# A change to a kernel

A Trainium2 kernel in raw Bass for eight cores. Each change is traced through the code before it is run; then its result is given, and at the end why.

## The inputs

From the reference program:

~~~python
D_MODEL = 1024
BATCH = 32
SEQ = 2048
DEPTH = 1
CHUNK = 64
RET_HEADS = 4
RET_HEAD_DIM = 128
RET_WIDTH = RET_HEADS * RET_HEAD_DIM
ROPE_BASE = 10000.0
SG_BLOCK = 128
SG_GROUPS = 4
SG_DIM = 128
SG_WIDTH = SG_GROUPS * SG_DIM
MIX_WIDTH = RET_WIDTH + SG_WIDTH
IN_SPLITS = (RET_WIDTH, RET_WIDTH, RET_WIDTH, RET_WIDTH, SG_WIDTH, SG_WIDTH)
IN_WIDTH = sum(IN_SPLITS)
D_FF = 4 * D_MODEL
PLE_DIM = 256
EPS = 1e-6
kernel_name = "hybrid_retention_gmlp_streaming_layer"
def setup_inputs(seed: int = 0) -> dict:
    key = jax.random.key(seed)
    ks = jax.random.split(key, 20)
    f32 = jnp.float32
    nrm = lambda k, shape, scale: jax.random.normal(k, shape, f32) * scale
    gain = lambda k, shape: 1.0 + 0.01 * jax.random.normal(k, shape, f32)
    return {
        "x": jax.random.normal(ks[0], (BATCH, SEQ, D_MODEL), f32),
        "p": jax.random.normal(ks[1], (DEPTH, BATCH, SEQ, PLE_DIM), f32),
        "g_mix": gain(ks[2], (DEPTH, D_MODEL)),
        "w_in": nrm(ks[3], (DEPTH, D_MODEL, IN_WIDTH), D_MODEL ** -0.5),
        "ret_norm_g": gain(ks[4], (DEPTH, RET_WIDTH)),
        "sg_norm_g": gain(ks[5], (DEPTH, SG_WIDTH)),
        "w_s": nrm(ks[6], (DEPTH, SG_GROUPS, SG_BLOCK, SG_BLOCK), SG_BLOCK ** -0.5),
        "b_s": gain(ks[7], (DEPTH, SG_GROUPS, SG_BLOCK)),
        "w_out": nrm(ks[8], (DEPTH, MIX_WIDTH, D_MODEL), MIX_WIDTH ** -0.5),
        "g_ffn": gain(ks[9], (DEPTH, D_MODEL)),
        "w_ff1": nrm(ks[10], (DEPTH, D_MODEL, D_FF), D_MODEL ** -0.5),
        "w_ff2": nrm(ks[11], (DEPTH, D_FF, D_MODEL), D_FF ** -0.5),
        "g_ple": gain(ks[12], (DEPTH, D_MODEL)),
        "w_ple_gate": nrm(ks[13], (DEPTH, D_MODEL, D_MODEL), D_MODEL ** -0.5),
        "w_ple": nrm(ks[14], (DEPTH, PLE_DIM, D_MODEL), PLE_DIM ** -0.5),
        "g_final": gain(ks[15], (D_MODEL,)),
    }
~~~

## The kernel

This version passes the check below. Parts that the changes do not touch are left out, as marked.

~~~python
import contextlib
import heapq
import numpy as np
import concourse.bass as bass
import concourse.mybir as mybir
from concourse.bass_utils import run_bass_kernel_spmd
F32 = mybir.dt.float32
BF16 = mybir.dt.bfloat16
AF = mybir.ActivationFunctionType
ALU = mybir.AluOpType
D = 1024
SEQ = 2048
TT = 512
NB = 4
EPS = 1e-6
N_CORES = 8
SEQ_PER_CORE = 4
TPS = SEQ // TT
# ... lines 19 to 26 left out
for _i in range(2):
    GAIN["wg%d" % _i] = 16
class Buf:
    __slots__ = ("pool", "seq", "slot", "left", "end", "writers", "readers", "ops")
    def __init__(self, pool):
        self.pool = pool
        self.slot = None
        self.left = 0
        self.end = 0.0
        self.writers = {}
        self.readers = {}
class Pool:
    def __init__(self, name, n, ordered=True):
        self.name, self.n, self.ordered = name, n, ordered
        self.next = 0
        self.free = [(0.0, i) for i in range(n)]
        self.bufs = []
        self.window = None
        self.lowest = 0
        self.taken = set()
class Op:
# ... lines 48 to 54 stand in the diff
        self.pools = {}
    def pool(self, name, n, ordered=True):
        self.pools[name] = Pool(name, n, ordered)
    def buf(self, pool):
        b = Buf(pool)
        b.seq = None
        return b
    def add(self, alts, reads=(), writes=(), vt=0.0, dma=None, nbytes=0, lock=(), margin=0.0):
        op = Op()
        op.alts = {e: d for e, (d, f) in alts.items()}
        op.fns = {e: f for e, (d, f) in alts.items()}
        op.eng = op.fn = None
        op.reads, op.writes, op.vt = list(reads), list(writes), vt
        op.dma, op.nbytes, op.lock, op.margin = dma, nbytes, lock, margin
        op.idx = len(self.ops)
        op.users, op.done = [], False
        deps = {}
        bufs = {}
        for b, s in op.reads:
            w = b.writers.get(s)
            if w is not None:
                deps[w.idx] = w
            bufs[id(b)] = b
        for b, s in op.writes:
            w = b.writers.get(s)
            if w is not None:
                deps[w.idx] = w
            for r in b.readers.get(s, ()):
                deps[r.idx] = r
            bufs[id(b)] = b
        for b, s in op.reads:
            b.readers.setdefault(s, []).append(op)
        for b, s in op.writes:
            b.writers[s] = op
            b.readers[s] = []
        deps.pop(op.idx, None)
        op.deps = list(deps.values())
        op.nwait = len(op.deps)
        for d in op.deps:
            d.users.append(op)
        op.bufs = [b for b in bufs.values() if b.pool is not None]
        for b in op.bufs:
            if b.seq is None:
                b.seq = (op.vt, op.idx)
                self.pools[b.pool].bufs.append(b)
            b.left += 1
        self.ops.append(op)
        return op
# ... lines 103 to 216 left out
class Tracker:
# ... lines 218 to 226 left out
        st = self.phys.get(k)
# ... lines 228 to 240 left out
    def add(self, op):
        eng, dma = op.eng, op.dma
# ... lines 243 to 355 left out
MM = 0.2160
MS = 0.056
def t_dve(n, mode=1):
    return (n / mode + 150) / 960.0
def t_act(n):
    return 0.19 + n / 1200.0
T512 = 0.62
A512P = 0.69
P512 = 1.29
TINY = 0.17
TILE = 190.0
KN_NSLOT = dict(ring=5, TG=4, x=15, hT=16, qk=8, v=6, ktok=2, PT=2, y=2, sq=2, pT=1,
                rot=1, rel=3, rsB=4, scr=7, st=14, hl=2, rT=2, psum=8, Sbf=2)
C_GAIN, C_RET, C_SG, C_FIN, C_KD, C_EPSQ, C_DEC, C_W = 0, 24, 28, 32, 40, 44, 48, 52
def build(nseq):
    NT = nseq * TPS
    nc = bass.Bass("TRN2", target_bir_lowering=False, dynamic_dma_scratch_size=64)
    def din(name, shape, dt=F32):
        return nc.dram_tensor(name, list(shape), dt, kind="ExternalInput").ap()
    xT_d = din("xT", [NT, 128, 8, TT])
    pT_d = din("pT", [NT, 128, 2, TT])
# ... lines 377 to 385 left out
    out_d = nc.dram_tensor("out", [NT, 128, 8, TT], F32, kind="ExternalOutput").ap()
# ... lines 387 to 393 left out
    def sb(name, shape, dt):
        return es.enter_context(nc.sbuf_tensor(name, list(shape), dt))
    with es:
        T = {}
# ... lines 398 to 407 left out
        T["pT"] = sb("pTs", [128, N["pT"], 2, TT], BF16)
# ... lines 409 to 411 left out
        T["scr"] = sb("scr", [128, N["scr"], 512], F32)
        T["st"] = sb("st", [128, N["st"], 40], F32)
        T["hl"] = sb("hl", [128, N["hl"], 12], BF16)
        T["rT"] = sb("rT", [12, N["rT"], 128], BF16)
        T["Sbf"] = sb("Sbf", [128, N["Sbf"], 512], BF16)
        wple = sb("wple_s", [128, 2, D], BF16)
        Sst = sb("Sst", [128, 512], F32)
        ident = sb("ident", [128, 128], BF16)
        sel = sb("sel", [12, 512], BF16)
        ones = sb("ones", [128, 1], BF16)
        cs = sb("cs_s", [128, C_W], F32)
# ... lines 423 to 425 left out
        NEGH = sb("NEGH", [128, 4], F32)
        psum = es.enter_context(nc.psum_tensor("ps", [128, 8, 512], F32))
        def ap(b):
            return T[b.pool][:, b.slot]
        def ps(b):
            return psum[:, b.slot, :]
        def psb(b):
            return psum[:, b.slot, :].bitcast(BF16)
        def stc(b, i, n=1):
            return T["st"][:, b.slot, i:i + n]
        C = {}
        def const(name):
            C[name] = g.buf(None)
            return (C[name], 0)
        def c(name):
            return (C[name], 0)
        def csc(i, n=1):
            return cs[:, i:i + n]
        def dma(out, in_, reads, writes, vt, key, nbytes, q="sp", margin=0.0):
            g.add({q: (0.1, lambda e: e.dma_start(out=out(), in_=in_()))}, reads, writes, vt, dma=key, nbytes=nbytes,
# ... lines 446 to 455 stand in the diff
        sI = g.buf("x")
        dma(lambda: ap(sI)[:, 0, 0:128], lambda: ident_d[:, :], [], [(sI, 0)], -98.91, lambda: ("x2", sI.slot), 65536)
        dma(lambda: ap(sI)[0:12, 1, :], lambda: sel_d[:, :], [], [(sI, 1)], -98.91, lambda: ("x3", sI.slot), 16384)
        g.add({"dve": (0.2, lambda e: e.tensor_copy(out=ident[:, :], in_=ap(sI)[:, 0, 0:128]))},
              [(sI, 0)], [const("ident")], V0)
        g.add({"dve": (0.3, lambda e: e.tensor_copy(out=sel[:, :], in_=ap(sI)[0:12, 1, :]))},
              [(sI, 1)], [const("sel")], V0)
        g.add({"pool": (0.3, lambda e: e.memset(NEGH[:, :], -0.5))}, [], [const("NEGH")], V0)
        g.add({"pool": (0.3, lambda e: e.memset(ones[:, :], 1.0))}, [], [const("ones")], V0)
        g.add({"dve": (TINY, lambda e: e.tensor_scalar(out=csc(C_RET, 4), in0=csc(C_RET, 4), scalar1=0.5 * 128.0 ** 0.5, scalar2=None,
                                                      op0=ALU.mult))}, [c("cs")], [const("reth")], V0 + 1)
# ... lines 467 to 469 left out
        dma(lambda: ap(sW).rearrange("p a b -> p (a b)")[:, 0:640], lambda: wm_d[:, :], [], [(sW, 0), (sW, 1)], 14.0,
            lambda: ("x2", sW.slot), 327680)
        g.add({"dve": (0.7, lambda e: e.tensor_tensor(
            out=wsTb[:, :].rearrange("p (g i) -> p g i", g=4),
            in0=ap(sW)[:, 0, :].rearrange("p (g i) -> p g i", g=4),
            in1=ap(sW)[:, 1:2, 0:128].to_broadcast([128, 4, 128]), op=ALU.mult))},
            [(sW, 0), (sW, 1)], [const("wsTb")], 20.0)
        wb_buf = {}
        def UB(b):
            return [(b, k) for k in range(8)]
# ... lines 480 to 485 left out
        def load_unit(name, vt, wbvt=30.0, late=0.0):
# ... lines 487 to 489 left out
            if name not in wb_buf:
                wb_buf[name] = g.buf(None)
                for i in range(4):
# ... lines 493 to 495 left out
                    if name == "v":
                        mu = g.buf("st")
                        v8 = lambda s=s: ap(s).rearrange("p a (h d) -> p (a h) d", h=4)
                        g.add({"dve": (1.25, lambda e, v8=v8, mu=mu: e.reduce_sum(out=stc(mu, 0, 8), in_=v8(),
                                                                                axis=mybir.AxisListType.X))},
                              [(s, 0), (s, 1)], [(mu, 0)], vt + 1)
                        g.add({"dve": (TINY, lambda e, mu=mu: e.tensor_scalar(
                            out=stc(mu, 8, 8), in0=stc(mu, 0, 8), scalar1=1.0 / 128.0, scalar2=None, op0=ALU.mult))},
                            [(mu, 0)], [(mu, 1)], vt + 1)
                        g.add({"pool": (2.45, lambda e, v8=v8, mu=mu: e.tensor_tensor(
                            out=v8(), in0=v8(), in1=stc(mu, 8, 8)[:, :, None].to_broadcast([128, 8, 128]),
                            op=ALU.subtract))},
                            [(mu, 1), (s, 0), (s, 1)], [(s, 0), (s, 1)], vt + 1, lock=("pool",))
                    sc = unit_scale(name, 2 * i)
                    if sc is not None:
                        for j in range(2):
                            kc = 2 * i + j
                            col, cn = unit_scale(name, kc)
                            def o_(kc=kc):
                                return ap(b)[:, kc, :]
                            def i_(s=s, j=j):
                                return ap(s)[:, j, :]
                            g.add(both(512,
# ... lines 519 to 533 stand in the diff
                dma(lambda: ap(b).rearrange("p k n -> p (k n)"), lambda: wb_d[u], [(wb_buf[name], 0)], UB(b),
                    vt, lambda: (ring, b.slot), 1048576)
            return b
        for kc in range(2):
            s = g.buf("x")
            dma(lambda s=s: ap(s).rearrange("p a b -> p (a b)"), lambda kc=kc: wple_d[:, kc, :], [], [(s, 0), (s, 1)],
                TILE * 1.6, lambda s=s: ("xl", s.slot), 524288)
            g.add(both(1024, lambda e, s=s, kc=kc: e.tensor_scalar(
                out=wple[:, kc, :], in0=ap(s).rearrange("p a b -> p (a b)"), scalar1=0.5, scalar2=None, op0=ALU.mult),
                lambda e, s=s, kc=kc: e.activation(out=wple[:, kc, :], in_=ap(s).rearrange("p a b -> p (a b)"),
                                                   func=AF.Copy, scale=0.5)),
                  [(s, 0), (s, 1)], [const("wple%d" % kc)], TILE * 1.6 + 1, lock=("dve",))
        Sst_b = g.buf(None)
        prev = {"Sbf": None}
        def mmgroup(out, lhs, rhs, n, start=0, total=None):
            total = n if total is None else total
# ... lines 550 to 554 left out
            return {"pe": (n * MM, fn)}
        def transposes(outb, srcf, n):
            def fn(e):
                r = None
                for k in range(n):
                    r = e.transpose(out=psb(outb)[:, k * 128:(k + 1) * 128], in_=srcf(k), identity=ident[:, :])
                return r
            return {"pe": (n * MS, fn)}
        X = {}
        def xk(t, k):
            return ap(X[t][k // 2])[:, k % 2, :]
        def xr(t, k):
            return (X[t][k // 2], k % 2)
        def load_x(t, vt):
            X[t] = [g.buf("x") for _ in range(4)]
            for j in range(4):
# ... lines 571 to 612 stand in the diff
                                                              op=ALU.mult))}, [(st, "rs")], [(st, "d")], vt)
                g.add({"dve": (TINY + .02, lambda e: e.tensor_tensor(
                    out=stc(st, 16, 16).rearrange("p (b h) -> p b h", b=4),
                    in0=stc(st, 8, 4)[:, :, None].to_broadcast([128, 4, 4]),
                    in1=csc(C_KD, 4)[:, None, :].to_broadcast([128, 4, 4]), op=ALU.mult))},
                    [(st, "d"), c("cs")], [(st, "r2")], vt)
# ... lines 619 to 655 stand in the diff
        class Cell:
            def __init__(self, v, sc):
                self.v, self.sc = v, sc
            def adv(self, us):
                self.v += us * self.sc
        class Mixer:
            pass
        def m_prep(t, vx, vn):
            m = Mixer()
            m.t, m.tp = t, t % TPS
            load_x(t, vx)
            m.n1 = cast(t, vn)
            m.st, m.rb = norm(t, 0, vn)
            m.A1 = [(m.n1, j) for j in range(4)]
            m.qp = "hT" if t == 1 else "qk"
            m.vp = "hT" if t == 1 else "v"
            m.qk, m.V, m.KT, m.PT, m.GS, m.YR, m.SVN = {}, {}, {}, {}, {}, {}, {}
            return m
        def m_rot(m, vt):
            m.rot = g.buf("x" if m.t == 1 else "rot")
            dma(lambda: ap(m.rot).rearrange("p a b -> p (a b)"), lambda: ROT_d[m.tp].rearrange("p a b -> p (a b)"), [],
                [(m.rot, 0)], vt, lambda: ("xl" if m.t == 1 else "rl", m.rot.slot), 524288)
        def m_qk(m, u, base, vt):
# ... lines 679 to 687 left out
            for h in range(4):
# ... lines 689 to 694 left out
                m1, m2 = g.buf("scr"), g.buf("scr")
# ... lines 696 to 713 left out
                fad = lambda e, m1=m1, m2=m2, o=o: e.tensor_tensor(out=ap(o), in0=ap(m1), in1=ap(m2), op=ALU.add)
                g.add({"pool": (P512, fad), "dve": (0.78, fad)}, [(m1, 0), (m2, 0), (m2, 1)], [(o, 0)], vt.v,
                      lock=("pool", "dve"))
# ... lines 717 to 733 left out
        def m_X2(m, b, vt):
# ... lines 735 to 745 left out
            p2 = g.buf("psum")
# ... lines 747 to 753 left out
            o2 = m.PT[b] = g.buf("PT")
# ... lines 755 to 764 left out
        def m_Y(m, b, vt):
# ... lines 766 to 772 left out
            def pv(e):
                r = None
                for h in range(4):
                    hs = slice(h * 128, (h + 1) * 128)
# ... lines 777 to 781 left out
            if not last:
                bu = g.buf("psum")
                def upd(e):
                    r = None
                    for h in range(4):
                        hs = slice(h * 128, (h + 1) * 128)
# ... lines 788 to 793 left out
                else:
                    fd = lambda e: e.tensor_tensor(
                        out=Sst[:, :].rearrange("p (h d) -> p h d", h=4), in0=Sst[:, :].rearrange("p (h d) -> p h d", h=4),
                        in1=csc(C_DEC, 4)[:, :, None].to_broadcast([128, 4, 128]), op=ALU.mult)
                    g.add({"pool": (P512, fd), "dve": (T512 + .1, fd)}, [(Sst_b, 0), c("cs")], [(Sst_b, 0)], vt.v,
                          lock=("pool", "dve"))
                    g.add({"dve": (T512, lambda e: e.tensor_tensor(out=Sst[:, :], in0=Sst[:, :], in1=ps(bu), op=ALU.add))},
                          [(bu, 0), (Sst_b, 0)], [(Sst_b, 0)], vt.v)
                nb = prev["Sbf"] = g.buf("Sbf")
# ... lines 803 to 807 left out
            def ssq(e):
                r = None
                for h in range(4):
                    hs = slice(h * 128, (h + 1) * 128)
# ... lines 812 to 829 left out
        def m_yT(m, b, vt):
# ... lines 831 to 833 left out
            o_ = lambda: ap(ym)[:, 0:4, b * 128:(b + 1) * 128]
            i_ = lambda: psb(p)[:, 0:512].rearrange("p (k n) -> p k n", k=4)
# ... lines 836 to 838 left out
        def m_ret(m, u, vt):
# ... lines 840 to 842 left out
            for b in range(NB):
# ... lines 844 to 846 left out
                if b + 2 < NB:
# ... lines 848 to 850 left out
                vt.adv(8 * MM)
            m_yT(m, NB - 1, vt)
        def m_sv(m, u, vt):
            for b in range(NB):
                p = tok_mm(m, u, b, vt)
                svg, s3 = g.buf("scr"), g.buf("st")
                g.add({"act": (A512P, lambda e, p=p, svg=svg, b=b: e.activation(
                    out=ap(svg), in_=ps(p), func=AF.Gelu_apprx_tanh, scale=stc(m.st, 4 + b)))},
                      [(p, 0), (m.st, "rs")], [(svg, 0)], vt.v)
                g.add({"dve": (T512, lambda e, s3=s3, svg=svg: e.bn_stats(out=stc(s3, 0, 6), in_=ap(svg)))},
                      [(svg, 0)], [(s3, "s6")], vt.v)
                g.add({"dve": (0.18, lambda e, s3=s3: e.bn_aggr(out=stc(s3, 6, 2), in_=stc(s3, 0, 6)))},
                      [(s3, "s6")], [(s3, "mv")], vt.v)
                g.add({"dve": (TINY, lambda e, s3=s3: e.tensor_scalar(out=stc(s3, 8), in0=stc(s3, 7), scalar1=EPS,
                                                                    scalar2=None, op0=ALU.add))},
                      [(s3, "mv")], [(s3, "a")], vt.v)
# ... lines 867 to 876 stand in the diff
            for k in range(4):
                ks = slice(k * 128, (k + 1) * 128)
                p = g.buf("psum")
                g.add(mmgroup(lambda p=p: ps(p), lambda kc, ks=ks: ap(u)[:, kc, ks],
                              lambda kc: ap(n1)[:, kc, :], 8), UB(u) + m.A1, [(p, 0)], vt.v)
                ug = g.buf("scr")
                g.add({"dve": (T512, lambda e, p=p, ug=ug: e.tensor_tensor(out=ap(ug), in0=ps(p), in1=ap(m.rb), op=ALU.mult))},
                      [(p, 0), (m.rb, 0)], [(ug, 0)], vt.v)
                g.add({"act": (t_act(512), lambda e, ug=ug: e.activation(out=ap(ug), in_=ap(ug), func=AF.Gelu_apprx_tanh))},
                      [(ug, 0)], [(ug, 0)], vt.v)
                vt.adv(8 * MM)
                p2 = g.buf("psum")
                def sg(e, p2=p2, ks=ks):
                    r = None
                    for b in range(NB):
                        r = e.matmul(ps(p2)[:, b * 128:(b + 1) * 128], ap(m.SVN[b])[:, ks], wsTb[:, ks],
                                     start=True, stop=True)
                    return r
                g.add({"pe": (4 * MS, sg)}, [(m.SVN[b], 0) for b in range(NB)] + [c("wsTb")], [(p2, 0)], vt.v)
                s = g.buf("scr")
                g.add({"dve": (T512 + .04, lambda e, k=k, ks=ks, s=s, p2=p2: e.scalar_tensor_tensor(
                    out=ap(s).rearrange("p (b i) -> p b i", b=NB), in0=ps(p2).rearrange("p (b i) -> p b i", b=NB),
# ... lines 899 to 901 left out
                g.add({"pool": (P512, fm), "dve": (T512, fm)}, [(s, 0), (ug, 0)], [(ym, 4 + k)], vt.v,
                      lock=("pool", "dve"))
                vt.adv(4 * MS)
        def m_out(m, us, vt):
            t, ym = m.t, m.ym
            YA = [(ym, i) for i in range(8)]
            for d in range(8):
                u = us[d // 4]
                js = slice((d % 4) * 128, (d % 4 + 1) * 128)
# ... lines 911 to 927 left out
        def f_up(t, u, n, h, vt):
            n2, rb = N2[t]
# ... lines 930 to 939 left out
        def f_down(t, us, dh, h, vt):
            n = len(us)
            fb = [g.buf("psum") for _ in range(4)]
            for fg in range(n):
                u = us[fg]()
                for j in range(4):
                    js = slice(j * 128, (j + 1) * 128)
# ... lines 947 to 962 left out
        def gate(t, v0, span):
            vt = Cell(v0, span / 20.0)
            s = g.buf("x")
            dma(lambda: ap(s).rearrange("p a b -> p (a b)"), lambda: pT_d[t].rearrange("p k n -> p (k n)"), [],
                [(s, 0), (s, 1)], v0 - 35, lambda: ("xl", s.slot), 524288)
            pt = g.buf("pT")
            g.add(both(1024, lambda e: e.tensor_copy(out=ap(pt), in_=ap(s)),
                       lambda e: e.activation(out=ap(pt), in_=ap(s), func=AF.Copy)), [(s, 0), (s, 1)], [(pt, 0)], v0 - 30,
                  lock=("dve",))
            n3 = cast(t, v0 - 10)
            rb = norm(t, 2, v0 - 10)[1]
            A3 = [(n3, j) for j in range(4)]
            us = None
            for d in range(8):
                if d % 4 == 0:
                    u = load_unit("wg%d" % (d // 4), vt.v - 25)
                js = slice((d % 4) * 128, (d % 4 + 1) * 128)
                ds = slice(d * 128, (d + 1) * 128)
                p, p2, gt = g.buf("psum"), g.buf("psum"), g.buf("scr")
                g.add(mmgroup(lambda p=p: ps(p), lambda k, u=u, js=js: ap(u)[:, k, js], lambda k: ap(n3)[:, k, :], 8),
                      UB(u) + A3, [(p, 0)], vt.v)
                g.add({"dve": (T512, lambda e, p=p, gt=gt: e.tensor_tensor(out=ap(gt), in0=ps(p), in1=ap(rb), op=ALU.mult))},
                      [(p, 0), (rb, 0)], [(gt, 0)], vt.v)
                g.add({"act": (t_act(512), lambda e, gt=gt: e.activation(out=ap(gt), in_=ap(gt), func=AF.Tanh, scale=0.5))},
                      [(gt, 0)], [(gt, 0)], vt.v)
                g.add(mmgroup(lambda p2=p2: ps(p2), lambda k, ds=ds: wple[:, k, ds], lambda k: ap(pt)[:, k, :], 2),
                      [(pt, 0), c("wple0"), c("wple1")], [(p2, 0)], vt.v)
                g.add({"dve": (T512, lambda e, p2=p2, gt=gt: e.scalar_tensor_tensor(
                    out=ap(gt), in0=ap(gt), scalar=1.0, in1=ps(p2), op0=ALU.add, op1=ALU.mult))},
                    [(gt, 0), (p2, 0)], [(gt, 0)], vt.v)
                fad = lambda e, gt=gt, d=d: e.tensor_tensor(out=xk(t, d), in0=xk(t, d), in1=ap(gt), op=ALU.add)
                g.add({"pool": (P512, fad), "dve": (0.78, fad)}, [(gt, 0), xr(t, d)], [xr(t, d)], vt.v,
                      lock=("pool", "dve"))
                vt.adv(10 * MM)
            fb = norm(t, 3, vt.v)[1]
            for k in range(8):
                g.add({"dve": (T512 + .04, lambda e, k=k: e.scalar_tensor_tensor(
                    out=xk(t, k), in0=xk(t, k), scalar=csc(C_FIN + k), in1=ap(fb), op0=ALU.mult, op1=ALU.mult))},
                    [xr(t, k), (fb, 0), c("cs")], [xr(t, k)], vt.v, lock=("dve",))
                if k % 2 == 1:
                    j = k // 2
# ... lines 1004 to 1009 stand in the diff
            if t == 3:
                v0 += 70.0
                vt = Cell(v0, 0.6 * TILE / 66.0)
            m = m_prep(t, v0 - 45, v0 - 25)
            m_rot(m, v0 - 20)
            for name, base in (("q", 0), ("k", 4)):
                m_qk(m, load_unit(name, vt.v - 25), base, vt)
            m_v(m, load_unit("v", vt.v - 25), vt)
            m_ret(m, load_unit("g", vt.v - 25), vt)
            m_sv(m, load_unit("sv", vt.v - 25), vt)
            m_u(m, load_unit("u", vt.v - 25), vt)
            m_out(m, [load_unit("o%d" % h, vt.v - 25 + h) for h in range(2)], vt)
        def pair_front():
            vt = Cell(0.0, 1.0)
            LD = 60.0
# ... lines 1025 to 1031 stand in the diff
            m_rot(m1, -69.0)
            m_qk(m1, uq, 0, vt)
            m_qk(m1, uk, 4, vt)
# ... lines 1035 to 1048 stand in the diff
            m_out(m1, uo, vt)
            vt.sc = (2 * TILE - vt.v) / 222.0
            for q in range(4):
                h = {0: {}, 1: {}}
                for n in range(2):
                    u = load_unit("w1_%d" % (2 * q + n), vt.v - LD)
                    for t in (0, 1):
                        f_up(t, u, n, h[t], vt)
                for dh in range(2):
                    u = load_unit("w2_%d_%d" % (dh, q), vt.v - LD)
                    for t in (0, 1):
                        f_down(t, [lambda: u], dh, h[t], vt)
        for t in range(NT):
            if t == 0:
                pair_front()
            elif t >= 2:
                mixer(t)
                ffn(t)
            if t >= 1:
                for s in ((0, 1) if t == 1 else (t,)):
                    v0 = (t + 1 + 0.08) * TILE
                    span = 0.3 * TILE
# ... lines 1071 to 1080 stand in the diff
        build.order = order
        tr = Tracker()
        for op in order:
            tr.add(op)
        tr.finalize()
        final_keys = list(tr.dma_cum)
        sems = {}
        for e in ("pe", "act", "dve", "pool"):
            sems[e] = es.enter_context(nc.semaphore("s_" + e))
        for i, k in enumerate(tr.dma_cum):
            sems[("dma", k)] = es.enter_context(nc.semaphore("d%d" % i))
        for k, v in tr.dma_cum.items():
            assert v < 60000, (k, v)
        with nc.Block() as block:
# ... lines 1095 to 1107 left out
            def _(eobj):
                _emit_engine("sp", eobj, tr, sems)
                for k in final_keys:
                    eobj.wait_ge(sems[("dma", k)], tr.dma_cum[k])
    return nc
def make_in_maps(inputs, n_cores, nseq):
    f32 = np.float32
    cst = _host_consts()
    NT = nseq * TPS
# ... lines 1117 to 1120 left out
    cs = np.concatenate(
# ... lines 1122 to 1130 left out
    wg = np.asarray(inputs["w_ple_gate"], f32)[0]
    col = {"q": 0, "k": 1, "v": 2, "g": 3, "u": 4, "sv": 5}
# ... lines 1133 to 1149 left out
    wple = np.asarray(inputs["w_ple"], f32)[0].reshape(2, 128, D).transpose(1, 0, 2)
# ... lines 1151 to 1162 left out
    for ci in range(n_cores):
        b0 = ci * nseq
        m = dict(shared)
        xs = x[b0:b0 + nseq].reshape(nseq * SEQ, D)
# ... lines 1167 to 1171 left out
def kernel(x, p, g_mix, w_in, ret_norm_g, sg_norm_g, w_s, b_s, w_out, g_ffn,
# ... lines 1173 to 1179 left out
    NT = SEQ_PER_CORE * TPS
# ... lines 1181 to 1183 left out
~~~

## The check

Each version is built for the chip and then run in the instruction-level simulator with its race detector on. The run must end, and the outputs must be finite and agree with the reference within bounds. A version can fail by a data race, a semaphore race, a deadlock, NaN or inf, wrong values, a read of memory that it has not written, or a refusal by the build. The simulator fills memory that was never written with NaN and refuses most reads of bytes that still belong to an earlier tile.

## Change 1, to the kernel above

~~~diff
--- before.py
+++ after.py
@@ -48,7 +48,7 @@
     __slots__ = ("eng", "alts", "fns", "fn", "reads", "writes", "vt", "deps", "users", "nwait", "ready",
                  "bufs", "idx", "dma", "nbytes", "start", "end", "lock", "marked", "key", "val", "waits",
                  "clock", "rank", "done", "margin")
-SEM_LAT = {"pe": 0.30, "act": 0.12, "dve": 0.19, "pool": 0.17, "sp": 0.05}
+SEM_LAT = {"pe": 0.30, "act": 0.12, "dve": 0.19, "pool": 0.17, "sp": 2.0}
 class Graph:
     def __init__(self):
         self.ops = []
@@ -446,10 +446,12 @@
                   margin=margin)
         def cload(name, dst, src, vt, nbytes=65536):
             dma(lambda: dst, lambda: src, [], [const(name)], vt, "c_" + name, nbytes)
-        def both(n, fd, fa=None, mode=2):
+        def both(n, fd, fa=None, mode=2, pool=False):
             a = {"dve": (t_dve(n, mode), fd)}
             if fa is not None:
                 a["act"] = (t_act(n), fa)
+            if pool:
+                a["pool"] = (0.15 + n * 0.0017, fd)
             return a
         V0 = -100.0
         cload("cs", cs[:, :], cs_d[:, :], V0, 24576)
@@ -519,15 +521,15 @@
                                        lambda e, o_=o_, i_=i_, col=col: e.tensor_scalar(
                                            out=o_(), in0=i_(), scalar1=csc(col), scalar2=None, op0=ALU.mult),
                                        lambda e, o_=o_, i_=i_, col=col: e.activation(
-                                           out=o_(), in_=i_(), func=AF.Copy, scale=csc(col))),
-                                  [(s, j), c(cn)], [(b, kc)], vt + 1, lock=("dve",))
+                                           out=o_(), in_=i_(), func=AF.Copy, scale=csc(col)), pool=True),
+                                  [(s, j), c(cn)], [(b, kc)], vt + 1, lock=("dve", "pool"))
                     else:
                         def o2(i=i):
                             return ap(b)[:, 2 * i:2 * i + 2, :]
                         g.add(both(1024,
                                    lambda e, o2=o2, s=s: e.tensor_copy(out=o2(), in_=ap(s)),
-                                   lambda e, o2=o2, s=s: e.activation(out=o2(), in_=ap(s), func=AF.Copy)),
-                              [(s, 0), (s, 1)], [(b, 2 * i), (b, 2 * i + 1)], vt + 1, lock=("dve",))
+                                   lambda e, o2=o2, s=s: e.activation(out=o2(), in_=ap(s), func=AF.Copy), pool=True),
+                              [(s, 0), (s, 1)], [(b, 2 * i), (b, 2 * i + 1)], vt + 1, lock=("dve", "pool"))
                 dma(lambda: wb_d[u], lambda: ap(b).rearrange("p k n -> p (k n)"), UB(b), [(wb_buf[name], 0)],
                     vt + wbvt, lambda: ("ws" + ring, b.slot), 1048576, margin=late)
             else:
@@ -571,42 +573,47 @@
                 dma(lambda b=X[t][j]: ap(b).rearrange("p a b -> p (a b)"),
                     lambda j=j: xT_d[t, :, 2 * j:2 * j + 2, :].rearrange("p a b -> p (a b)"), [],
                     [(X[t][j], 0), (X[t][j], 1)], vt + 0.01 * j, lambda b=X[t][j]: ("xl", b.slot), 524288)
-        def norm(t, which, vt):
+        def norm(t, which, vt, half=None):
+            c0, W = (0, TT) if half is None else (half * 256, 256)
+            nb = W // 128
+            xreg = (lambda j: [(X[t][j], 0), (X[t][j], 1)]) if half is None else (lambda j: [(X[t][j], "h%d" % half)])
             p, st = g.buf("psum"), g.buf("st")
             acc = None
             for j in range(4):
                 s = g.buf("sq")
-                g.add({"act": (t_act(1024), lambda e, s=s, j=j: e.activation(out=ap(s), in_=ap(X[t][j]), func=AF.Square))},
-                      [(X[t][j], 0), (X[t][j], 1)], [(s, 0)], vt)
-                if t < 2 and which < 2:
+                g.add({"act": (t_act(2 * W), lambda e, s=s, j=j: e.activation(
+                    out=ap(s)[:, :, 0:W], in_=ap(X[t][j])[:, :, c0:c0 + W], func=AF.Square))},
+                      xreg(j), [(s, 0)], vt)
+                if (t < 2 and which < 2) or (t == NT - 1 and which >= 2):
                     def psums(e, a=s, j=j):
                         r = None
                         for k in range(2):
-                            for b in range(NB):
+                            for b in range(nb):
                                 r = e.matmul(ps(p)[:, b:b + 1], ap(a)[:, k, b * 128:(b + 1) * 128], ones[:, :],
-                                             start=(j == 0 and k == 0 and b == 0), stop=(j == 3 and k == 1 and b == NB - 1))
+                                             start=(j == 0 and k == 0 and b == 0), stop=(j == 3 and k == 1 and b == nb - 1))
                         return r
-                    g.add({"pe": (0.45, psums)}, [(s, 0), c("ones")], [(p, 0)], vt)
+                    g.add({"pe": (0.055 * 2 * nb, psums)}, [(s, 0), c("ones")], [(p, 0)], vt)
                 elif acc is None:
                     acc = s
                 else:
-                    g.add({"dve": (0.70, lambda e, s=s, a=acc: e.tensor_tensor(out=ap(a), in0=ap(a), in1=ap(s), op=ALU.add))},
+                    g.add({"dve": (0.17 + W * 0.00105, lambda e, s=s, a=acc: e.tensor_tensor(
+                        out=ap(a)[:, :, 0:W], in0=ap(a)[:, :, 0:W], in1=ap(s)[:, :, 0:W], op=ALU.add))},
                           [(s, 0), (acc, 0)], [(acc, 0)], vt, lock=("dve",))
             if acc is not None:
-                g.add({"dve": (0.45, lambda e, a=acc: e.tensor_tensor(out=ap(a)[:, 0, :], in0=ap(a)[:, 0, :],
-                                                                     in1=ap(a)[:, 1, :], op=ALU.add))},
+                g.add({"dve": (0.17 + W * 0.00055, lambda e, a=acc: e.tensor_tensor(
+                    out=ap(a)[:, 0, 0:W], in0=ap(a)[:, 0, 0:W], in1=ap(a)[:, 1, 0:W], op=ALU.add))},
                       [(acc, 0)], [(acc, 0)], vt, lock=("dve",))
                 def sums(e, a=acc):
                     r = None
-                    for b in range(NB):
+                    for b in range(nb):
                         r = e.matmul(ps(p)[:, b:b + 1], ap(a)[:, 0, b * 128:(b + 1) * 128], ones[:, :], start=True, stop=True)
                     return r
-                g.add({"pe": (0.26, sums)}, [(acc, 0), c("ones")], [(p, 0)], vt)
-            g.add({"dve": (TINY, lambda e: e.tensor_scalar(out=stc(st, 0, 4), in0=ps(p)[:, 0:4], scalar1=1.0 / D,
+                g.add({"pe": (0.065 * nb, sums)}, [(acc, 0), c("ones")], [(p, 0)], vt)
+            g.add({"dve": (TINY, lambda e: e.tensor_scalar(out=stc(st, 0, nb), in0=ps(p)[:, 0:nb], scalar1=1.0 / D,
                                                           scalar2=EPS, op0=ALU.mult, op1=ALU.add))},
                   [(p, 0)], [(st, "ms")], vt)
-            g.add({"pool": (1.05, lambda e: e.tensor_tensor(out=stc(st, 4, 4), in0=stc(st, 0, 4), in1=NEGH[:, 0:4],
-                                                           op=ALU.pow))},
+            g.add({"pool": (1.05 if nb == 4 else 0.75, lambda e: e.tensor_tensor(
+                out=stc(st, 4, nb), in0=stc(st, 0, nb), in1=NEGH[:, 0:nb], op=ALU.pow))},
                   [(st, "ms"), c("NEGH")], [(st, "rs")], vt)
             if which == 0:
                 g.add({"dve": (TINY, lambda e: e.tensor_tensor(out=stc(st, 8, 4), in0=stc(st, 4, 4), in1=stc(st, 4, 4),
@@ -619,37 +626,41 @@
                 g.add({"dve": (TINY, lambda e: e.tensor_scalar(out=stc(st, 12, 4), in0=stc(st, 4, 4), scalar1=0.5,
                                                               scalar2=None, op0=ALU.mult))},
                       [(st, "rs")], [(st, "rh")], vt)
-            hl, rT, p1, p2 = g.buf("hl"), g.buf("rT"), g.buf("psum"), g.buf("psum")
-            g.add({"dve": (TINY, lambda e: e.tensor_copy(out=ap(hl)[:, 0:4], in_=stc(st, 4, 4)))},
+            hl, rT = g.buf("hl"), g.buf("rT")
+            g.add({"dve": (TINY, lambda e: e.tensor_copy(out=ap(hl)[:, 0:nb], in_=stc(st, 4, nb)))},
                   [(st, "rs")], [(hl, 0)], vt)
-            g.add({"dve": (TINY, lambda e: e.tensor_tensor(out=stc(st, 8, 4), in0=stc(st, 4, 4), in1=ap(hl)[:, 0:4],
+            g.add({"dve": (TINY, lambda e: e.tensor_tensor(out=stc(st, 8, nb), in0=stc(st, 4, nb), in1=ap(hl)[:, 0:nb],
                                                           op=ALU.subtract))},
                   [(st, "rs"), (hl, 0)], [(st, "d")], vt)
-            g.add({"dve": (TINY, lambda e: e.tensor_copy(out=ap(hl)[:, 4:8], in_=stc(st, 8, 4)))},
+            g.add({"dve": (TINY, lambda e: e.tensor_copy(out=ap(hl)[:, 4:4 + nb], in_=stc(st, 8, nb)))},
                   [(st, "d")], [(hl, 1)], vt)
-            g.add({"dve": (TINY, lambda e: e.tensor_tensor(out=ap(hl)[:, 8:12], in0=stc(st, 8, 4), in1=ap(hl)[:, 4:8],
+            g.add({"dve": (TINY, lambda e: e.tensor_tensor(out=ap(hl)[:, 8:8 + nb], in0=stc(st, 8, nb), in1=ap(hl)[:, 4:4 + nb],
                                                           op=ALU.subtract))},
                   [(st, "d"), (hl, 1)], [(hl, 2)], vt)
-            g.add({"pe": (0.1, lambda e: e.matmul(ps(p1)[0:12, 0:128], ap(hl), ident[:, :], start=True, stop=True))},
-                  [(hl, 0), (hl, 1), (hl, 2), c("ident")], [(p1, 0)], vt)
-            g.add({"dve": (0.3, lambda e: e.tensor_copy(out=T["rT"][:, rT.slot], in_=ps(p1)[0:12, 0:128]))},
-                  [(p1, 0)], [(rT, 0)], vt)
+            if nb < 4:
+                g.add({"pool": (0.2, lambda e: e.memset(ap(hl).rearrange("p (a b) -> p a b", a=3)[:, :, nb:4], 0.0))},
+                      [], [(hl, 3)], vt)
+            g.add({"pe": (0.1, lambda e: e.matmul(ps(p)[0:12, 128:256], ap(hl), ident[:, :], start=True, stop=True))},
+                  [(hl, 0), (hl, 1), (hl, 2), c("ident")] + ([(hl, 3)] if nb < 4 else []), [(p, 0), (p, 1)], vt)
+            g.add({"dve": (0.3, lambda e: e.tensor_copy(out=T["rT"][:, rT.slot], in_=ps(p)[0:12, 128:256]))},
+                  [(p, 1)], [(rT, 0)], vt)
             def bc(e):
                 r = None
-                for b in range(NB):
+                for b in range(nb):
                     bs = slice(b * 128, (b + 1) * 128)
-                    r = e.matmul(ps(p2)[:, bs], sel[:, bs], T["rT"][:, rT.slot], start=True, stop=True)
+                    r = e.matmul(ps(p)[:, bs], sel[:, bs], T["rT"][:, rT.slot], start=True, stop=True)
                 return r
-            g.add({"pe": (4 * MS, bc)}, [(rT, 0), c("sel")], [(p2, 0)], vt)
+            g.add({"pe": (nb * MS, bc)}, [(rT, 0), c("sel")], [(p, 0), (p, 1)], vt)
             rb = g.buf("rsB")
-            g.add({"act": (t_act(512), lambda e: e.activation(out=ap(rb), in_=ps(p2), func=AF.Copy))},
-                  [(p2, 0)], [(rb, 0)], vt)
+            g.add({"act": (t_act(W), lambda e: e.activation(out=ap(rb)[:, 0:W], in_=ps(p)[:, 0:W], func=AF.Copy))},
+                  [(p, 0), (p, 1)], [(rb, 0)], vt)
             return st, rb
-        def cast(t, vt):
+        def cast(t, vt, on_dve=False):
             dst = g.buf("TG")
             for j in range(4):
                 g.add(both(1024, lambda e, j=j: e.tensor_copy(out=ap(dst)[:, 2 * j:2 * j + 2, :], in_=ap(X[t][j])),
-                           lambda e, j=j: e.activation(out=ap(dst)[:, 2 * j:2 * j + 2, :], in_=ap(X[t][j]), func=AF.Copy)),
+                           None if on_dve else lambda e, j=j: e.activation(out=ap(dst)[:, 2 * j:2 * j + 2, :], in_=ap(X[t][j]),
+                                                                                 func=AF.Copy)),
                       [(X[t][j], 0), (X[t][j], 1)], [(dst, j)], vt, lock=("dve",))
             return dst
         N2 = {}
@@ -867,10 +878,11 @@
                 g.add({"pool": (0.6, lambda e, s3=s3: e.tensor_tensor(out=stc(s3, 9), in0=stc(s3, 8), in1=NEGH[:, 0:1],
                                                                     op=ALU.pow))},
                       [(s3, "a"), c("NEGH")], [(s3, "r")], vt.v)
-                o = m.SVN[b] = g.buf("v")
-                g.add({"dve": (0.58, lambda e, s3=s3, svg=svg, o=o: e.tensor_scalar(
-                    out=ap(o), in0=ap(svg), scalar1=stc(s3, 6), scalar2=stc(s3, 9), op0=ALU.subtract, op1=ALU.mult))},
-                    [(svg, 0), (s3, "mv"), (s3, "r")], [(o, 0)], vt.v, lock=("dve",))
+                o = m.SVN[b] = g.buf(m.vp)
+                fs = lambda e, s3=s3, svg=svg, o=o: e.tensor_scalar(
+                    out=ap(o), in0=ap(svg), scalar1=stc(s3, 6), scalar2=stc(s3, 9), op0=ALU.subtract, op1=ALU.mult)
+                g.add({"dve": (0.58, fs)} if m.t > 1 else {"dve": (0.58, fs), "pool": (1.1, fs)},
+                      [(svg, 0), (s3, "mv"), (s3, "r")], [(o, 0)], vt.v, lock=("dve", "pool"))
                 vt.adv(8 * MM)
         def m_u(m, u, vt):
             n1, ym = m.n1, m.ym
@@ -1004,6 +1016,79 @@
                     dma(lambda j=j: out_d[t, :, 2 * j:2 * j + 2, :].rearrange("p a b -> p (a b)"),
                         lambda j=j: ap(X[t][j]).rearrange("p a b -> p (a b)"), [(X[t][j], 0), (X[t][j], 1)], [],
                         vt.v - 20, lambda j=j: ("xs", X[t][j].slot), 524288)
+        def gate_halves(t, v0):
+            vt = Cell(v0, 1.0)
+            s = g.buf("x")
+            dma(lambda: ap(s).rearrange("p a b -> p (a b)"), lambda: pT_d[t].rearrange("p k n -> p (k n)"), [],
+                [(s, 0), (s, 1)], v0 - 35, lambda: ("xl", s.slot), 524288)
+            pt = g.buf("pT")
+            g.add(both(1024, lambda e: e.tensor_copy(out=ap(pt), in_=ap(s)),
+                       lambda e: e.activation(out=ap(pt), in_=ap(s), func=AF.Copy)), [(s, 0), (s, 1)], [(pt, 0)], v0 - 30,
+                  lock=("dve",))
+            n3 = cast(t, v0 - 10, True)
+            rb = norm(t, 2, v0 - 10)[1]
+            A3 = [(n3, j) for j in range(4)]
+            us = [load_unit("wg%d" % h, v0 - 25 + h) for h in range(2)]
+            def do_half(half):
+                hs = slice(half * 256, half * 256 + 256)
+                hk = "h%d" % half
+                for j in range(4):
+                    p, p2, gt = g.buf("psum"), g.buf("psum"), g.buf("scr")
+                    gv = lambda gt=gt: ap(gt).rearrange("p (d n) -> p d n", d=2)
+                    def zmm(e, p=p, j=j):
+                        r = None
+                        for dd in range(2):
+                            d = 2 * j + dd
+                            js = slice((d % 4) * 128, (d % 4 + 1) * 128)
+                            for k in range(8):
+                                r = e.matmul(ps(p)[:, dd * 256:(dd + 1) * 256], ap(us[d // 4])[:, k, js], ap(n3)[:, k, hs],
+                                             start=(k == 0), stop=(k == 7))
+                        return r
+                    def pmm(e, p2=p2, j=j):
+                        r = None
+                        for dd in range(2):
+                            d = 2 * j + dd
+                            for k in range(2):
+                                r = e.matmul(ps(p2)[:, dd * 256:(dd + 1) * 256], wple[:, k, d * 128:(d + 1) * 128],
+                                             ap(pt)[:, k, hs], start=(k == 0), stop=(k == 1))
+                        return r
+                    g.add({"pe": (8 * MM, zmm)}, UB(us[j // 2]) + A3, [(p, 0)], vt.v)
+                    g.add({"dve": (T512, lambda e, p=p, gv=gv: e.tensor_tensor(
+                        out=gv(), in0=ps(p).rearrange("p (d n) -> p d n", d=2),
+                        in1=ap(rb)[:, None, hs].to_broadcast([128, 2, 256]), op=ALU.mult))},
+                        [(p, 0), (rb, 0)], [(gt, 0)], vt.v)
+                    g.add({"act": (t_act(512), lambda e, gt=gt: e.activation(out=ap(gt), in_=ap(gt), func=AF.Tanh, scale=0.5))},
+                          [(gt, 0)], [(gt, 0)], vt.v)
+                    g.add({"pe": (2 * MM, pmm)}, [(pt, 0), c("wple0"), c("wple1")], [(p2, 0)], vt.v)
+                    g.add({"dve": (T512, lambda e, p2=p2, gt=gt: e.scalar_tensor_tensor(
+                        out=ap(gt), in0=ap(gt), scalar=1.0, in1=ps(p2), op0=ALU.add, op1=ALU.mult))},
+                        [(gt, 0), (p2, 0)], [(gt, 0)], vt.v)
+                    fad = lambda e, gv=gv, j=j: e.tensor_tensor(out=ap(X[t][j])[:, :, hs], in0=ap(X[t][j])[:, :, hs],
+                                                              in1=gv(), op=ALU.add)
+                    fa = {"dve": (0.78, fad)} if (half, j) == (1, 3) else {"pool": (P512, fad)}
+                    g.add(fa, [(gt, 0), (X[t][j], 0), (X[t][j], 1)], [(X[t][j], hk)], vt.v, lock=("pool", "dve"))
+                    vt.adv(10 * MM)
+                fb = norm(t, 3, vt.v + (0 if half else 6), half)[1]
+                vf = vt.v + (0 if half else 30)
+                for j in range(4):
+                    for dd in range(2):
+                        k = 2 * j + dd
+                        xh = lambda k=k: xk(t, k)[:, hs]
+                        if half == 0 and k % 4 == 3:
+                            g.add({"pool": (0.85, lambda e, xh=xh: e.tensor_tensor(out=xh(), in0=xh(), in1=ap(fb)[:, 0:256],
+                                                                                 op=ALU.mult))},
+                                  [(X[t][j], hk), (fb, 0)], [(X[t][j], hk + "d%d" % dd)], vf, lock=("pool",))
+                            g.add({"act": (t_act(256) + .1, lambda e, xh=xh, k=k: e.activation(
+                                out=xh(), in_=xh(), func=AF.Copy, scale=csc(C_FIN + k)))},
+                                [(X[t][j], hk + "d%d" % dd), c("cs")], [(X[t][j], hk + "d%d" % dd)], vf)
+                        else:
+                            g.add({"dve": (0.43, lambda e, k=k, xh=xh: e.scalar_tensor_tensor(
+                                out=xh(), in0=xh(), scalar=csc(C_FIN + k), in1=ap(fb)[:, 0:256], op0=ALU.mult, op1=ALU.mult))},
+                                [(X[t][j], hk), (fb, 0), c("cs")], [(X[t][j], hk + "d%d" % dd)], vf, lock=("dve",))
+                    dma(lambda j=j: out_d[t, :, 2 * j:2 * j + 2, hs], lambda j=j: ap(X[t][j])[:, :, hs],
+                        [(X[t][j], hk + "d0"), (X[t][j], hk + "d1")], [], vt.v - 20, lambda j=j: ("xs", X[t][j].slot), 262144)
+            for half in range(2):
+                do_half(half)
         def mixer(t):
             v0 = (t - 1) * TILE
             vt = Cell(v0, 0.80 * TILE / 66.0)
@@ -1025,7 +1110,7 @@
             m0 = m_prep(0, -99.0, -50.0)
             uq = load_unit("q", -98.995, late=40.0)
             m_rot(m0, -98.9)
-            m1 = m_prep(1, -98.0, -45.0)
+            m1 = m_prep(1, -60.0, -45.0)
             uk = load_unit("k", -70.0, late=30.0)
             m_qk(m0, uq, 0, vt)
             m_qk(m0, uk, 4, vt)
@@ -1035,14 +1120,14 @@
             u = load_unit("v", -55.0, 80.0, 20.0)
             m_v(m0, u, vt)
             m_v(m1, u, vt)
-            u = load_unit("g", -45.0, 80.0, 20.0)
+            us = load_unit("sv", -45.0, 80.0, 20.0)
+            m_sv(m0, us, vt)
+            m_sv(m1, us, vt)
+            u = load_unit("g", -35.0, 80.0, 20.0)
             m_ret(m0, u, vt)
             m_ret(m1, u, vt)
-            us = load_unit("sv", -35.0, 80.0, 20.0)
             uu = load_unit("u", -25.0, 80.0, 20.0)
-            m_sv(m0, us, vt)
             m_u(m0, uu, vt)
-            m_sv(m1, us, vt)
             m_u(m1, uu, vt)
             uo = [load_unit("o%d" % h, vt.v - LD + 10 * h) for h in range(2)]
             m_out(m0, uo, vt)
@@ -1071,10 +1156,9 @@
                     if t == 1:
                         v0, span = 2 * TILE + 18.0 * s, 18.0
                     if t == NT - 1:
-                        v0 = NT * TILE + 40.0
-                    elif t == NT - 2:
-                        v0 = NT * TILE
-                    gate(s, v0, span)
+                        gate_halves(t, NT * TILE + 40.0)
+                    else:
+                        gate(s, v0, span)
         g.number()
         order = list_schedule(g)
         build.span = max(o.end for o in order)
~~~

### Trace

1. Inventory, in diff order.
- `SEM_LAT["sp"]` goes from 0.05 to 2.0: a number in the scheduler's model.
- `both(..., pool=False)` gains a Pool alternative. `load_unit` uses it for weight scaling and casts into ring slots.
- `norm` gains `half`, with `c0`, `W` and `nb`. It takes a PE-sum path for `t == NT - 1 and which >= 2`. Banks p, p1 and p2 fold into one bank `p` with regions 0 and 1. `(hl, 3)` is a new memset.
- `cast` gains `on_dve`.
- `m_sv` places SVN in `m.vp`, with a Pool alternative for tiles 0 and 1.
- `gate_halves` is new and covers the last tile, with x regions h0, h1 and h0d0 to h1d1.
- `pair_front` loads X[1] at -60 and runs both `m_sv` calls before both `m_ret` calls.
- The tile loop calls `gate_halves` for NT-1, and NT-2 takes the ordinary time.

2. `SEM_LAT`. Does a modelled latency alter an emitted wait? The printed use is a cost table. Waits come from `tr.add(op)` over `order`, so the value can reorder work but names no dependency. `list_schedule` itself is left out.

3. Pool casts in `load_unit`. Operands are SBUF: staging fp32 in, ring bf16 out, and scalar `csc(col)` is [128,1] fp32. No PSUM operand reaches Pool. For unit "v", the Pool subtract writes (s,0),(s,1) and the Pool scaling reads those names, so the graph carries an edge. The Trainium skill warns that consecutive Pool instructions are no barrier between cores, but both touch the same partitions per core. Whether the tracker emits a Pool-to-Pool wait is in left-out lines. The pair NEGH memset then `pow` on Pool already needs that handling.

4. `norm`, one bank. Full case: the stats matmuls write columns 0..3 under (p,0), and DVE reads `ps(p)[:, 0:nb]`. Then PE writes `ps(p)[0:12, 128:256]` declaring (p,0),(p,1), which puts it behind that DVE read. DVE copies rows 0..11 under (p,1). `bc` writes both regions, hence after the copy. ACT reads both. Every PE/DVE/ACT pair on this bank is ordered, so no collision. Start flags: each later `start=True` clears bits only, and the earlier sums have already been consumed. In `bc`, b=1 clears the bits of b=0, whose data stays.

5. PE sums in the new case, nb=2. The trip j=0,k=0,b=0 has start and clears the bank. At b=1 the bit is clear, so column 1 is overwritten. At k=1 both accumulate, and the last trip is j=3,k=1,b=1 with stop. No other matmul writes this bank in between, since the slot is held. Columns 0 and 1 receive 8 terms each, which is right for 1024 features. For which=2, nb=4 works the same with four columns.

6. Does hl hold unwritten values when nb=2? The copies fill 0:2 and 4:6, and the subtract fills 8:10. The memset through `rearrange(... a=3)[:, :, 2:4]` fills 2:4, 6:8 and 10:12 under (hl,3), and the matmul reads (hl,3). All 12 columns are defined. `sel[:, bs]` for b=0,1 picks rows b, 4+b and 8+b by the unchanged layout, giving columns 0:256, and ACT copies 0:256. Readers use `ap(fb)[:, 0:256]` only. The memset has no data dependency. Could it seize an hl slot early and starve an earlier norm? `Pool(..., ordered=True)` is the default and seq is (vt, idx), so earlier norms go first if hl is ordered. The pool declarations are left out, so some doubt stays.

7. `m_sv` with the new order. Tile 0: pool v has 6 slots, V takes 4 and SVN needs 4. SVN[0] and SVN[1] fit, while SVN[2] and SVN[3] wait for V slots, which `m_ret(m0)` frees. Can `m_ret` run? The waiting operations hold two `scr` (svg) and two `st` (s3), leaving 5 of 7 scr and most of 14 st. Their PSUM was already freed by the Gelu. `m_ret` does not need SVN, and its V[0] reads finish in `m_Y`. The circle does not close, provided the scheduler passes over blocked work. Tile 1: hT has 16 slots. q and k for four heads take 8, V 4 and SVN 4, which makes 16, and the FFN's hT buffers come later. Shapes match, since V already sits in `m.vp` and `ap(m.SVN[b])[:, ks]` reads 128 of 512.

8. `pair_front` loads. The x pool has 15 slots: X0 4, X1 4, rotation 1, leaving 6 for staging. The ring has 5: by the time o0 and o1 are loaded, q, k, v and sv can be released, leaving g, u, o0 and o1 to fit. The TG count is n1 and ym for two tiles, 4 of 4, as before.

9. `gate_halves`, naming. `fad` overwrites X columns `hs` but declares a write of (X,hk), while `cast` and the norm-2 Squares read (X,0),(X,1). Is the write-after-read ordered without an edge? zmm reads every (n3,j), so all casts are complete before p. The DVE multiply reads rb, which follows all four Squares. gt follows that multiply, and `fad` reads gt. Both hazards close by that chain. Half 1 touches 256:512, disjoint from half 0.

10. The final scale. Norm 3 of half 0 reads (X,"h0"), written by four `fad`s. The scale writes h0d0/h0d1 in place and reads fb, which follows all h0 Squares. For k=3 and 7, Pool multiplies, then ACT reads and writes the same name, an edge. The store reads both d-names, so it follows DVE or ACT. Trip (1,3) uses DVE for `fad`, and half-1 names are separate. Closed.

11. Stores. Shapes are [128,2,256] on both sides. Two stores per slot share ("xs", slot). The Trainium skill warns that an intermediate count on a shared semaphore proves nothing, but no later operation reuses these x slots. The remaining wait is `wait_ge(sems[("dma", k)], tr.dma_cum[k])` at the total, which needs every increment.

12. Operands and closures. `ps(p).rearrange("p (d n)")` is [128,2,256], and `ap(rb)[:, None, hs].to_broadcast` matches it. Pool gets only gt, X and fb, all SBUF. zmm: j=0 uses us[0] at js 0:256, and j=3 gives d=6,7 on us[1] at 256:512. UB(us[j//2]) names the same unit. Group dd=1's start clears the finished group's bits, not its data. `hs`, `hk` and `fb` are fixed per `do_half` call. Norm half 1 has its own `c0`=256.

13. Weighing. No printed line gives an unordered access, an unwritten read or an illegal operand. The riskiest new access is the in-place `fad` into X under `hk`, closed by its read of (gt,0), which follows A3 and rb. What remains is slot blocking in the left-out scheduler (v at 8 demanded of 6, hT at exactly 16, the free-running hl memset). The forecast is a pass.

Verdict before the run: it passes the check (chance of passing: 82 in 100).

### Result

The version passed the check. It also gave the right result on a Trainium2 chip.

## Why change 1 passed

A near version failed with a data race:

~~~text
RaceCondition: Single-core race (core 0)
READ(xb) without proper synchronization with prior op WRITE(xb) which is Pool instruction #621, but this READ is only synchronized with Pool instructions through #620.
Prior Instruction I-29788 :  PL TensorTensor out=[dt.float32@xb_set+6400:[[15360, 128], [512, 2], [1, 256]]] in=[dt.float32@xb_set+6400:[[15360, 128], [512, 2], [1, 256]], dt.float32@scr_set+1536:[[3584, 128], [1, 512]]] op=AluOpType.add  update:S[s_pool]++1
[cut]
~~~

From that version to this one:

~~~diff
--- before.py
+++ after.py
@@ -1030,5 +1030,5 @@
             A3 = [(n3, j) for j in range(4)]
             us = [load_unit("wg%d" % h, v0 - 25 + h) for h in range(2)]
-            for half in range(2):
+            def do_half(half):
                 hs = slice(half * 256, half * 256 + 256)
                 hk = "h%d" % half
@@ -1088,4 +1088,6 @@
                     dma(lambda j=j: out_d[t, :, 2 * j:2 * j + 2, hs], lambda j=j: ap(X[t][j])[:, :, hs],
                         [(X[t][j], hk + "d0"), (X[t][j], hk + "d1")], [], vt.v - 20, lambda j=j: ("xs", X[t][j].slot), 262144)
+            for half in range(2):
+                do_half(half)
         def mixer(t):
             v0 = (t - 1) * TILE
~~~

The easiest break is late binding. Operands are stored as lambdas and run only at emission, after `g.number()` and `list_schedule(g)`, while names such as `hk` in the read and write lists are evaluated at once. `fad`, `zmm`, `pmm`, `xh` and the store lambdas take `hs` from their enclosing scope, and the scale lambdas take `fb` the same way. `def do_half(half):` gives each half its own cells, so the columns match the declared regions.

In the near version, `for half in range(2):` shared one cell. At emission every `hs` was 256:512 and `fb` was the second half's, while operations of the first half still declared "h0". The message fits. Offset 6400 is 6 × 1024 + 256, so Pool instruction #621 adds into columns 256:512 of x slot 6. The READ was synchronized only through #620. The message does not name the reader; likely it is an access declared under another half's name but directed at the same columns. `norm` was immune, since `c0` belongs to its own call.

The rule comes from the code (Python closures) and from the message: the graph orders declared regions, so emitted addresses must agree with them.

The trace in hindsight. The forecast was right. Step 12 decided it, with "`hs`, `hk` and `fb` are fixed per `do_half` call", though only in passing; step 13 ranked the in-place `fad` as riskiest instead. Steps 9 and 10 on disjoint halves depend on that binding. The counts in steps 5, 7 and 8 agree with the printed sizes. Steps 3, 6, 7 and 8 lean on left-out lines: the tracker, the pool declarations, the contents of `sel`, and the scheduler. The pass settles the open slot-blocking doubt, since `list_schedule(g)` finished. The separate chip run gave the right result; it does not prove the Pool-to-Pool ordering of step 3 for every timing.

To carry over. When a loop body adds operations whose operand lambdas run at emission, check that every loop-dependent name they use is bound per trip, by default argument or by a function call, so that the emitted columns match the regions declared at once.
